# Four-layer transformer with retention, sparse attention and memory on 256 tokens

A Trainium2 kernel in Tile, and a series of changes to it. Each change is traced through the code, then its result is given.

The kernel runs the layers on two tiles of 128 rows; each layer is a feed-forward block, a mixer (retention, `dsa` or `nsa`, each with attention to a memory), an output projection and a second feed-forward block. Weight units are fetched by DMA into `raw` slots, split into `hi` and `lo` float32r halves, and multiplied in three passes by `mm3` into PSUM banks. The generator of each row tile issues the projections, while attention groups and `y_turn` calls wait as closures in `queue[t]`; each `tick` pops up to `self.rate` entries (initially 1) per queue, in order. In `nsa`, three branches (compressed, and the two key sets of `attention`) add their gated results into the heads of `y`, and `y_turn` transposes blocks of 128 columns of `y` into new `sh`/`sl` tiles for the output projection. Semaphores are generated from the traced accesses, and each tile takes one of its tag's slots at its first write.

## The inputs

The reference program's inputs, by name, type and shape:

~~~text
x: float32 [1, 256, 1024]
mem: float32 [1, 256, 1024]
ffn_norm: float32 [4, 2, 1024]
ffn_w_gate: float32 [4, 2, 1024, 2816]
ffn_w_up: float32 [4, 2, 1024, 2816]
ffn_w_down: float32 [4, 2, 2816, 1024]
mix_norm: float32 [4, 1024]
w_out: float32 [4, 1024, 1024]
mem_norm: float32 [4, 1024]
mem_w_kv: float32 [4, 1024, 512]
mem_qn: float32 [4, 64]
mem_kn: float32 [4, 64]
ret_w_in: float32 [2, 1024, 2560]
dsa_w_in: float32 [1, 1024, 1736]
dsa_qn: float32 [1, 64]
dsa_kn: float32 [1, 64]
nsa_w_in: float32 [1, 1024, 2596]
nsa_qn: float32 [1, 64]
nsa_kn: float32 [1, 3, 64]
nsa_cmp_pos_k: float32 [1, 32, 64]
nsa_cmp_pos_v: float32 [1, 32, 64]
nsa_cmp_wk: float32 [1, 32, 64, 64]
nsa_cmp_wv: float32 [1, 32, 64, 64]
~~~

## The kernel

This version passes the check below. Parts that the changes do not touch are left out, as marked.

~~~python
from contextlib import ExitStack
import numpy as np
import concourse.bass as bass
import concourse.tile as tile
from concourse import mybir
F32 = mybir.dt.float32
F32R = mybir.dt.float32r
BF = mybir.dt.bfloat16
AF = mybir.ActivationFunctionType
OP = mybir.AluOpType
AX = mybir.AxisListType
PSUM = bass.MemoryType.PSUM
DEPTH = 4
NEG = -1.0e30
GONE = -3.0e38
EPS = 1e-6
FFN_ORDER = [("g", 0), ("g", 1), ("g", 2), ("g", 3), ("d", 0), ("g", 4), ("g", 5), ("d", 1),
             ("g", 6), ("g", 7), ("d", 2), ("g", 8), ("g", 9), ("d", 3), ("g", 10), ("d", 5), ("d", 4)]
C_CS, C_TRI, C_GI, C_DK, C_CM, C_ANY, C_CCS, C_BM = 0, 256, 384, 390, 396, 524, 525, 653
C_N = 657
B_ID, B_NEG, B_TRI, B_CMP = 0, 128, 256, 512
B_N = 542
def constants():
    f = np.zeros((128, C_N), np.float32)
    inv = np.float32(10000.0) ** (-np.arange(32, dtype=np.float32) / np.float32(32))
    def cs(pos):
        ang = (pos.astype(np.float32)[:, None] * inv[None, :]).astype(np.float64)
        c, s = np.cos(ang), np.sin(ang)
        return np.concatenate([c, c, -s, s], axis=1)
    p = np.arange(128)
    for t in range(2):
        f[:, C_CS + 128 * t:C_CS + 128 * (t + 1)] = cs(p + 128 * t)
    f[:60, C_CCS:C_CCS + 128] = cs(np.repeat(31 + 16 * np.arange(15), 4))
    f[:60, C_BM:C_BM + 4] = np.tile(np.arange(4), 15)[:, None] == np.arange(4)
# ... lines 35 to 43 left out
    b[:, B_TRI + 128:B_TRI + 256] = p[None, :] > p[:, None]
    for t in range(2):
        b[:, B_CMP + 15 * t:B_CMP + 15 * t + 15] = (31 + 16 * np.arange(15))[None, :] > (p + 128 * t)[:, None]
    return f, b.astype(mybir.dt.np(BF))
HALVES = 9
WAIT = {"rq": 2, "rk": 3, "mq": 1, "dq": 1, "ik": 3, "dk": 4, "iq": 1, "nk": 3, "h": 2, "mkv": 4, "m0": 2, "m1": 1,
        "z": 1, "ck": 3, "cv": 4, "g": 2}
FLIP, BACK = (9, 9, 9), 8
CMPAT, MEMAT = (0, 1), (1, 2)
TURNS = [[6, 7, 0, 1], [2, 3, 4, 5]]
WARM = 9
A1, A2, A4 = 12, 13, 9
BANKS = {"A": ("A", 4), "B": ("B", 2), "C": ("C", 2)}
CHUNK_DECAY = [float(np.exp(128 * np.log(1.0 - 2.0 ** (-5.0 - h)))) for h in range(6)]
class Net:
    def __init__(self, ctx, tc, a, layers):
        self.tc, self.nc, self.a = tc, tc.nc, a
        self.layers = layers
        def pool(name, **k):
            return ctx.enter_context(tc.tile_pool(name=name, bufs=1, **k))
        self.cp, self.wp, self.ap, self.sp = pool("const"), pool("weights"), pool("act"), pool("small")
        self.ps = pool("psum", space=PSUM)
        self.units, self.raw, self.parts = [], {}, {}
        self.n_fetch = self.n_split = 0
        self.seq, self.due, self.queue, self.rate, self.memkv = [], [], [[], []], 1, {}
        self.st, self.splits = [{}, {}], []
        self.plan()
    def t4(self, shape, name, dt=F32):
        return self.ap.tile(shape, dt, name=name, tag="a4", bufs=A4)
    def t2(self, shape, name, dt=F32):
        return self.ap.tile(shape, dt, name=name, tag="a2", bufs=A2)
    def t1(self, shape, name, dt=F32):
        return self.ap.tile(shape, dt, name=name, tag="a1", bufs=A1)
    def ts(self, n, name):
        if n <= 16:
            return self.sp.tile([128, n], F32, name=name, tag="s16", bufs=40)
        return self.sp.tile([128, n], F32, name=name, tag="s60", bufs=5)
    def bank(self, name, kind):
        tag, bufs = BANKS[kind]
        return self.ps.tile([128, 512], F32, name=name, tag=tag, bufs=bufs)
    def pA(self, name):
        return [self.bank(f"{name}{b}", "A") for b in range(2)]
    def pB(self, name):
        return self.bank(name, "B")
    def pC(self, name):
        return self.bank(name, "C").rearrange("p (a b) -> p a b", a=4)
    def plan(self):
        a = self.a
        def ffn(i, j):
            for kind, u in FFN_ORDER:
                if kind == "g":
                    self.units.append(("w", [a["gu"][i, j, u, 0], a["gu"][i, j, u, 1]], None))
                elif u < 5:
                    self.units.append(("w", [a["dn"][i, j, 2 * u], a["dn"][i, j, 2 * u + 1]], None))
                else:
                    self.units.append(("w", [a["dn"][i, j, 10]], None))
        def memory(i):
            self.units.append(("w", [a["memT"]], None))
            self.units.append(("w", [a["mkv"][i, 0], a["mkv"][i, 1]], i))
            self.seq.append((len(self.units) - 2, 2))
        def both(n, first=0):
            self.seq += [(n, first), (n, 1 - first)]
        for j, i in enumerate(self.layers):
            n = len(self.units)
            ffn(i, 0)
            for u in range(n, len(self.units)):
                both(u)
            if j == 0:
                memory(i)
            kind = i % 3
            names = {0: ["ret"] * 5, 1: ["dsa0", "dsa1", "dsa2", "dsa2"],
                     2: ["nsa0", "nsa0", "nsa0", "nsa1", "nsa2", "nsa3"]}[kind]
            seen = {}
            for x, n in enumerate(names):
                u = seen[n] = seen.get(n, -1) + 1
                w = a[n]
                idx = (i // 3, u) if n == "ret" else (u,)
                self.units.append(("w", [w[idx + (0,)], w[idx + (1,)]], None))
                both(len(self.units) - 1, x >= FLIP[kind])
            if j + 1 < len(self.layers):
                memory(self.layers[j + 1])
            for u in range(2):
                self.units.append(("w", [a["wout"][i, u, 0], a["wout"][i, u, 1]], None))
            n = len(self.units)
            f = int(len(names) > FLIP[kind])
            self.seq += [(n - 2, f), (n - 1, f), (n - 2, 1 - f), (n - 1, 1 - f)]
            ffn(i, 1)
            for u in range(n, len(self.units)):
                both(u, f if u - n < BACK else 0)
    def fetch(self):
        u = self.n_fetch
        if u >= len(self.units):
            return
        self.n_fetch += 1
        self.raw[u] = []
        for ap in self.units[u][1]:
            n = ap.shape[1]
            r = self.wp.tile([128, n], F32, name="raw", tag="raw", bufs=3)
            if u == 0:
                self.nc.sync.dma_start(r[:, :n // 2], ap[:, :n // 2])
                self.nc.sync.dma_start(r[:, n // 2:], ap[:, n // 2:])
            else:
                self.nc.sync.dma_start(r, ap)
            self.raw[u].append(r)
    def split(self):
        nc, u = self.nc, self.n_split
        if u >= len(self.units):
            return
        self.n_split += 1
        self.parts[u] = []
        gain = self.units[u][2]
        def quarter(b, r, q):
            n = r.shape[1]
            hi = self.wp.tile([128, n // 2], F32R, name="hi", tag="hi", bufs=HALVES)
            lo = self.wp.tile([128, n // 2], F32R, name="lo", tag="lo", bufs=HALVES)
# ... lines 159 to 173 left out
    def split_some(self, n, upto=-1):
        while self.splits and (n > 0 or self.splits[0][0] <= upto):
            self.splits.pop(0)[1]()
            n -= 1
    def advance(self):
        self.fetch()
        self.split()
    def mm3(self, out, ah, al, bh, bl, start, stop):
        mm = self.nc.tensor.matmul
        mm(out, ah, bh, start=start, stop=False)
        mm(out, ah, bl, start=False, stop=False)
        mm(out, al, bh, start=False, stop=stop)
    def project(self, out, s, u, order=range(8)):
        pr = self.parts[u]
        n = pr[0][0].shape[1] // 2
        order = list(order)
        for i, k in enumerate(order):
            wh, wl = pr[k // 2]
            c = slice(k % 2 * n, k % 2 * n + n)
            self.mm3(out[:, :n], s[0][:, k], s[1][:, k], wh[:, c], wl[:, c], i == 0, i == len(order) - 1)
            if i == 3:
                self.tick()
        return n
    def tick(self):
        due, self.due = self.due, []
        for n, fn in due:
            if n <= 1:
                fn()
            else:
                self.due.append((n - 1, fn))
        self.split_some(1 if len(self.splits) < 9 else 2)
        for q in self.queue:
            for _ in range(self.rate):
                if q:
                    q.pop(0)()
    def later(self, n, fn):
        self.due.append((n, fn))
    def flush(self, t):
        due, self.due = self.due, []
        for _, fn in due:
            fn()
        while self.queue[t]:
            self.queue[t].pop(0)()
    def rsqrt(self, ss, n, mul, add, name, rows=128):
        nc = self.nc
        m = self.ts(n, name + "_m")
        nc.gpsimd.tensor_scalar(m[:rows], ss, mul, add, op0=OP.mult, op1=OP.add)
        r = self.ts(n, name)
        nc.gpsimd.tensor_tensor(r[:rows], m[:rows], self.neghalf[:rows, :n], op=OP.pow)
        return r
    def norm_half(self, t, g, b, st):
        nc = self.nc
        if b == 0:
            st["s"] = (self.ap.tile([128, 8, 128], F32R, name=f"sh{t}", bufs=1),
                       self.ap.tile([128, 8, 128], F32R, name=f"sl{t}", bufs=1))
        hi, lo = st["s"]
        p = self.pC("pT")
        for k in range(4):
            c = 4 * b + k
            nc.tensor.transpose(p[:, k], self.X[t][:, c * 128:(c + 1) * 128], self.ident)
        for k in range(4):
            c = 4 * b + k
# ... lines 236 to 239 left out
    def norm_stats(self, t, st):
# ... lines 241 to 249 left out
        st["n"] = (st["s"], r, rh, r2)
    def rope(self, dst, src, cs, heads, name, dup=0):
        nc = self.nc
        c, s = cs
        n = heads * 64
        a = (self.t2 if n > 256 else self.t1)([128, heads, 64], name + "_a")
        b = (self.t2 if n > 256 else self.t1)([128, heads, 64], name + "_b")
        shp = [128, heads, 64]
        v = src.rearrange("p (h d) -> p h d", d=64)
        bc = lambda x, w: x[:, None, :].to_broadcast([128, heads, w])
        nc.vector.tensor_mul(a, v, bc(c, 64))
        nc.vector.tensor_mul(b[:, :, :32], v[:, :, 32:], bc(s[:, :32], 32))
        nc.vector.tensor_mul(b[:, :, 32:], v[:, :, :32], bc(s[:, 32:], 32))
        return a, b
    def head_sq(self, src, heads, scale, name):
        nc = self.nc
        n = heads * 64
        sq = (self.t2 if n > 256 else self.t1)([128, heads, 64], name + "_sq")
        nc.scalar.activation(sq.rearrange("p h d -> p (h d)"), src, AF.Square, scale=scale)
        ss = self.ts(heads, name + "_ss")
        nc.vector.tensor_reduce(ss, sq, axis=AX.X, op=OP.add)
        return ss
    def turn(self, dst, srcs, eng, rows=128):
        nc = self.nc
        p = self.pC("pT")
        for k, s in enumerate(srcs):
            nc.tensor.transpose(p[:, k, :rows], s, self.ident[:rows, :rows])
        if eng == "act":
            nc.scalar.activation(dst, p[:, :len(srcs), :rows], AF.Copy)
        else:
            nc.vector.tensor_copy(dst, p[:, :len(srcs), :rows])
    def group(self, nk, heads, mask, scale, values, out, name):
        nc = self.nc
        nh = len(heads)
        m = nh // 2
        nch = nk // 128
        k = {}
        def weights():
            S = k["S"] = self.pA(name + "_s")
            Sv = [x[:, :m * nk].rearrange("p (m k) -> p m k", k=nk) for x in S]
            for b in range(2):
                if mask is not None:
                    n = mask.shape[1]
                    nc.tensor.matmul(Sv[b][:, :, nk - n:], self.cb[:, B_NEG:B_NEG + 128],
                                     mask[:, None, :].to_broadcast([128, m, n]), start=True, stop=True)
                for h in range(b, nh, 2):
                    nc.tensor.matmul(Sv[b][:, h // 2], heads[h][0](), heads[h][1], start=mask is None, stop=True,
                                     skip_group_check=mask is not None)
            mx = self.ts(nh, "mx")
            nb = self.ts(nh, "nb")
            swap = lambda x: x.rearrange("p (m b) -> p b m", b=2)
            P = k["P"] = self.t4([128, nh, nk], name + "_p")
            for b in range(2):
                nc.vector.tensor_reduce(swap(mx)[:, b], Sv[b], axis=AX.X, op=OP.max)
                nc.vector.scalar_tensor_tensor(swap(nb)[:, b], swap(mx)[:, b], -1.0, swap(scale)[:, b],
                                               op0=OP.mult, op1=OP.mult)
                for h in range(b, nh, 2):
                    nc.scalar.activation(P[:, h], Sv[b][:, h // 2], AF.Exp, bias=nb[:, h:h + 1],
                                         scale=scale[:, h:h + 1])
        def products():
            P = k["P"]
            items = [(h, c) for b in range(2) for h in range(b, nh, 2) for c in range(nch)]
            O = k["S"][0][:, :nh * 65].rearrange("p (h d) -> p h d", d=65)
            for g in range(0, len(items), 4):
                it = items[g:g + 4]
                PT = self.t2([128, 4, 128], name + "_pt")
                self.turn(PT[:, :len(it)], [P[:, h, c * 128:(c + 1) * 128] for h, c in it],
                          "act" if (g // 4) % 2 else "dve")
                for j, (h, c) in enumerate(it):
                    nc.tensor.matmul(O[:, h], PT[:, j], values(c, h), start=c == 0, stop=c == nch - 1)
            den = self.ts(nh, "den")
            nc.vector.reciprocal(den, O[:, :, 64])
            out(O, den)
        return weights, products
    def push_groups(self, t, groups):
        q = self.queue[t]
        for i, (w, p) in enumerate(groups):
            q.append(w)
            if i:
                q.append(groups[i - 1][1])
        q.append(groups[-1][1])
    def y_turn(self, t, ops, y, ks):
        nc = self.nc
        if not ops:
            ops["s"] = (self.ap.tile([128, 8, 128], F32R, name=f"sh{t}", bufs=1),
                        self.ap.tile([128, 8, 128], F32R, name=f"sl{t}", bufs=1))
        st = ops["s"]
        p = self.pC("pT")
        for i, k in enumerate(ks):
            nc.tensor.transpose(p[:, i], y[:, k * 128:(k + 1) * 128], self.ident)
        i = 0
        while i < len(ks):
            j = i + 1
            while j < len(ks) and ks[j] == ks[j - 1] + 1:
                j += 1
            d = slice(ks[i], ks[i] + j - i)
            nc.scalar.activation(st[0][:, d], p[:, i:j], AF.Copy)
            nc.vector.tensor_sub(st[1][:, d], p[:, i:j], st[0][:, d].bitcast(F32))
            i = j
    def mem_chain(self):
        for i in self.layers:
            um = yield
            self.mem_kv(i, um, um + 1)
    def mem_kv(self, i, um, uw):
# ... lines 354 to 356 left out
        V = self.t2([128, 2, 4, 65], "mV")
        self.memkv[i] = kT, V
        nc.gpsimd.memset(V[:, :, :, 64:65], 1.0)
        class Stationary:
            def __init__(self, tiles, c):
                self.t, self.c = [x.rearrange("p (k m) -> p k m", k=4) for x in tiles], c
            def __getitem__(self, key):
                return self.t[key[1] // 4][:, key[1] % 4, self.c]
        for m in range(2):
# ... lines 366 to 368 left out
            r = self.rmem[m]
            k0 = self.t1([128, 4, 64], "mk0")
            nc.scalar.activation(k0.rearrange("p h d -> p (h d)"), p[:, :256], AF.Copy, scale=r)
            nc.scalar.activation(V[:, m, :, :64], p[:, 256:].rearrange("p (h d) -> p h d", d=64),
                                 AF.Copy, scale=r)
            sq = self.t1([128, 4, 64], "mksq")
            nc.gpsimd.tensor_tensor(sq, k0, k0, op=OP.mult)
            ss = self.ts(4, "mss")
            nc.vector.tensor_reduce(ss, sq, axis=AX.X, op=OP.add)
            rk = self.rsqrt(ss, 4, 1.0 / 64, EPS, "mrk")
            k1 = self.t1([128, 4, 64], "mk1")
            nc.gpsimd.tensor_tensor(k1, k0, rk[:, :, None].to_broadcast([128, 4, 64]), op=OP.mult)
            def turn(k1=k1, c=c):
                pt = self.pC("pT")
                for j in range(2):
                    nc.tensor.transpose(pt[:, j], k1[:, 2 * j:2 * j + 2].rearrange("p h d -> p (h d)"), self.ident)
                nc.scalar.activation(kT[:, :, c], pt[:, :2], AF.Copy, scale=self.mqk[:, i:i + 1])
            self.later(WAIT["mkv"], turn)
            self.tick()
    def mem_query(self, t, i, src, r, y):
        nc = self.nc
        q = self.t1([128, 256], "mq")
        nc.scalar.activation(q, src, AF.Copy, scale=r)
        ss = self.head_sq(src, 4, r, "mq")
        sc = self.rsqrt(ss, 4, 1.0, 64 * EPS, "msc")
        qT = self.t1([128, 2, 128], "mqT")
        self.later(WAIT["mq"], lambda: self.turn(qT, [q[:, :128], q[:, 128:]], "dve"))
        kT, V = self.memkv[i]
        e = lambda h: slice(h % 2 * 64, h % 2 * 64 + 64)
        heads = [(lambda h=h: qT[e(h), h // 2], kT[e(h), h // 2]) for h in range(4)]
        def out(O, den):
            nc.vector.tensor_mul(y[:, 768:].rearrange("p (h d) -> p h d", d=64), O[:, :, :64],
                                 den[:, :, None].to_broadcast([128, 4, 64]))
        return self.group(256, heads, None, sc, lambda c, h: V[:, c, h], out, "mem")
    def retention(self, t, ops, i, nrm):
        nc, L = self.nc, self.L
        s, r, rh, r2 = nrm
        y = self.t4([128, 1024], f"y{t}")
        cst = self.cf
        que = self.queue[t]
        f = self.ts(6, "rf")
        nc.gpsimd.tensor_scalar(f, cst[:, C_GI:C_GI + 6], r, None, op0=OP.mult)
# ... lines 411 to 416 left out
        cs = self.cs(t)
        flat = lambda x: x.rearrange("p h d -> p (h d)")
        u = yield
        p = self.pB("p0")
        self.project(p, s, u)
        q = self.t2([128, 6, 64], "rq")
        a, b = self.rope(None, p[:, :384], cs, 6, "rrq")
        nc.vector.tensor_add(q, a, b)
# ... lines 425 to 439 left out
        A = self.t4([128, 2, 3, 128], "rA")
        def inner():
            S = self.pA("rs")
# ... lines 443 to 465 left out
        def outer():
            O = self.pA("ro")
# ... lines 468 to 497 left out
            for h in range(6):
                nc.scalar.activation(on[:, h], Ov(h), AF.Identity, bias=bi[:, h:h + 1], scale=sc[:, h:h + 1])
        que.append(outer)
        que.append(lambda: nc.vector.tensor_mul(y[:, :256], onf[:, :256], sg[:, :256]))
        u = yield
        p = self.pB("p4")
        self.project(p, s, u)
        nc.scalar.activation(th, p, AF.Tanh, scale=rh)
        nc.vector.scalar_tensor_tensor(sg[:, 256:], th, 1.0, p, op0=OP.add, op1=OP.mult)
        def last():
            nc.vector.tensor_mul(y[:, 256:768], onf[:, 256:], sg[:, 256:])
            self.y_turn(t, ops, y, [2, 3, 4, 5])
        que += [lambda: self.y_turn(t, ops, y, [6, 7, 0, 1]), last]
    def queries(self, t, p, r, cs, sc, z, qT):
        nc = self.nc
        ss = self.head_sq(p[:, :384], 6, r, "dq")
        rq = self.rsqrt(ss, 6, 1.0, 64 * EPS, "dq")
        nc.gpsimd.tensor_scalar(sc[:, 6 * z:6 * z + 6], rq, r, None, op0=OP.mult)
        q = self.t2([128, 6, 64], "dq")
        a, b = self.rope(None, p[:, :384], cs, 6, "dq")
        nc.vector.tensor_add(q, a, b)
        qt = self.t2([128, 3, 128], "dqT")
        qT.append(qt)
        flat = lambda x: x.rearrange("p h d -> p (h d)")
        self.later(WAIT["dq"], lambda: self.turn(qt, [flat(q[:, 2 * j:2 * j + 2]) for j in range(3)], "act"))
    def dsa(self, t, ops, i, nrm):
        nc, L = self.nc, self.L
        s, r, rh, r2 = nrm
        que = self.queue[t]
        nk = 128 * (t + 1)
        y = self.t4([128, 1024], f"y{t}")
        flat = lambda x: x.rearrange("p h d -> p (h d)")
        if t == 0:
            L["ikT"] = self.t1([128, 256], "ikT")
            L["kT"] = self.t1([128, 256], "kT")
            L["v"] = self.t1([128, 2, 65], "dv")
            nc.gpsimd.memset(L["v"][:, :, 64:65], 1.0)
        u = yield
        p = self.pB("p0")
        self.project(p, s, u)
        ab = lambda x: x.to_broadcast([128, 2, 64])
        a, b = self.rope(None, p[:, 0:64], self.cs(t), 1, "ik")
        ik0 = self.t1([128, 1, 64], "ik0")
        nc.vector.tensor_add(ik0, a, b)
        ik = self.t1([128, 2, 64], "ik")
        nc.vector.tensor_scalar(ik, ab(ik0), r, None, op0=OP.mult)
        ss = self.head_sq(p[:, 64:128], 1, r, "dk")
# ... lines 545 to 573 left out
        def score(h0):
            S = self.pA("is")
            Sv = [x[:, :2 * nk].rearrange("p (m k) -> p m k", k=nk) for x in S]
            rel = self.t4([128, 2, 2, nk], "rel")
            for b in range(2):
# ... lines 579 to 582 left out
                nc.scalar.activation(rel[:, b], Sv[b], AF.Relu)
            for h in range(h0, h0 + 4):
                nc.vector.scalar_tensor_tensor(acc[:, :nk], rel[:, h % 2, (h - h0) // 2], iw[:, h:h + 1],
                                               acc[:, :nk], op0=OP.mult, op1=OP.add)
        def select():
            for _ in range(8):
                m8 = self.ts(8, "m8")
                nc.vector.max(m8, acc[:, :nk])
                nc.vector.match_replace(acc[:, :nk], in_to_replace=m8, in_values=acc[:, :nk], imm_value=GONE)
            nc.vector.scalar_tensor_tensor(unsel[:, :nk], acc[:, :nk], GONE,
                                           self.cb[:, B_TRI + 256 - nk:B_TRI + 256],
                                           op0=OP.not_equal, op1=OP.max)
        que += [lambda: score(0), lambda: score(4), select]
        mask = unsel[:, :nk]
        sc = self.ts(12, "dsc")
        qT = []
        for z in range(2):
            u = yield
            p = self.pB("p2")
            self.project(p, s, u)
            self.queries(t, p, r, L["qcs"][t], sc, z, qT)
        steps = [[0, 1, 2, 3], [4, 5, 6, 7], [8, 9, 10, 11]] if t else [list(range(6)), list(range(6, 12))]
        groups = []
        e = lambda h: slice(h % 2 * 64, h % 2 * 64 + 64)
        for hs in steps:
            heads = [(lambda h=h: qT[h // 6][e(h), h % 6 // 2], L["kT"][e(h), :nk]) for h in hs]
            def out(O, den, hs=hs):
                nc.vector.tensor_mul(
                    y[:, hs[0] * 64:hs[-1] * 64 + 64].rearrange("p (h d) -> p h d", d=64), O[:, :, :64],
                    den[:, :, None].to_broadcast([128, len(hs), 64]))
                self.y_turn(t, ops, y, list(range(hs[0] // 2, hs[-1] // 2 + 1)))
            groups.append(self.group(nk, heads, mask, sc[:, hs[0]:hs[-1] + 1], lambda c, h: L["v"][:, c], out, "dsa"))
        que.append(lambda: self.y_turn(t, ops, y, [6, 7]))
        self.push_groups(t, groups)
    def nsa(self, t, ops, i, nrm):
        nc, L = self.nc, self.L
        s, r, rh, r2 = nrm
        que = self.queue[t]
        nk = 128 * (t + 1)
        nb = 15 if t else 7
        nr = 4 * nb
        y = self.t4([128, 1024], f"y{t}")
        flat = lambda x: x.rearrange("p h d -> p (h d)")
        cst = self.cf
        u = yield
        if t == 0:
            L["z"] = [self.t4([128, 16, 15, 4], f"z{c}") for c in "kv"]
            L["cw"] = self.wp.tile([128, 2048], F32, name="raw", tag="raw", bufs=3)
# ... lines 631 to 642 left out
        W = {}
        def blocks(c):
            pt = self.pC("pT")
            for g in range(4):
                nc.tensor.transpose(pt[:, g], kc[:, c, g].rearrange("p a d -> p (a d)"), self.ident)
            for l2 in range(2):
                e = slice(64 * l2, 64 * l2 + 64)
                for half in range(2):
                    m0 = 1 if (half and not t) else 0
                    m1 = 7 if (t and not half) else 8
                    n0 = m0 + 8 * t - half
                    n = m1 - m0
                    src = pt[e].rearrange("p g (m l o) -> p l m g o", l=8, o=2)[:, :, m0:m1, :, l2]
                    pos = self.cpos[c][e, 8 * half:8 * half + 8]
                    nc.vector.tensor_tensor(
                        L["z"][c][e, 8 * half:8 * half + 8, n0:n0 + n], src,
                        pos[:, :, None, None].to_broadcast([64, 8, n, 4]), op=OP.add)
        def conv(c, kv):
            pc = self.pC("pT").rearrange("p a b -> p (a b)")
            for lp in range(16):
                nc.tensor.matmul(pc[:60, :64], L["z"][c][:, lp].rearrange("p n g -> p (n g)"), cw[:, c, lp],
                                 start=lp == 0, stop=lp == 15)
            nc.scalar.activation(kv, pc[:60, :64], AF.Copy)
        def compress_k():
            cm = self.t2([128, 512], "cm")[:60]
            kv, sq, ka, kb, kk = cm[:, :64], cm[:, 128:192], cm[:, 192:256], cm[:, 256:320], cm[:, 320:448]
# ... lines 669 to 678 left out
            nc.vector.tensor_scalar(kk.rearrange("p (a d) -> p a d", a=2),
                                    ka[:, None, :].to_broadcast([60, 2, 64]), rc[:60], None, op0=OP.mult)
        def compress_v():
            vv = self.t1([128, 64], "cv")[:60]
            conv(1, vv)
            nc.vector.tensor_mul(bd[:60], vv[:, None, :].to_broadcast([60, 4, 64]),
                                 cst[:60, C_BM:C_BM + 4, None].to_broadcast([60, 4, 64]))
            self.turn(ckT[:, None, :60], [W["kk"]], "dve", rows=60)
# ... lines 687 to 692 left out
        if t == 0:
            L["kT"] = self.t4([128, 4, 256], "nkT")
            L["v"] = [self.t2([128, 2, 4, 65], f"nv{c}") for c in "sw"]
            for v in L["v"]:
                nc.gpsimd.memset(v[:, :, :, 64:65], 1.0)
# ... lines 698 to 702 left out
        nc.gpsimd.tensor_scalar(rr, rk, r, None, op0=OP.mult)
        k = self.t2([128, 8, 64], "nk")
        for b_ in range(2):
            a, b = self.rope(None, p[:, 256 * b_:256 * b_ + 256], L["kcs"][b_][t], 4, "nk")
            nc.vector.tensor_add(k[:, 4 * b_:4 * b_ + 4], a, b)
        kn = self.t2([128, 8, 64], "nkn")
        nc.gpsimd.tensor_tensor(kn, k, rr[:, :, None].to_broadcast([128, 8, 64]), op=OP.mult)
        self.later(WAIT["nk"], lambda: self.turn(L["kT"][:, :, t * 128:t * 128 + 128],
                                        [flat(kn[:, 2 * j:2 * j + 2]) for j in range(4)], "act"))
        u = yield
        p = self.pB("p4")
        self.project(p, s, u)
        for b_ in range(2):
            nc.scalar.activation(L["v"][b_][:, t, :, :64],
                                 p[:, 256 * b_:256 * b_ + 256].rearrange("p (g d) -> p g d", d=64), AF.Copy, scale=r)
        sc = self.ts(12, "nsc")
        qT = []
        Q = lambda h: qT[h // 6][h % 2 * 64:h % 2 * 64 + 64, h % 6 // 2]
        mask = self.cb[:, B_TRI + 128:B_TRI + 256]
        state = {"seen": set()}
        def add(O, w, h0, n):
            i = h0
            while i < h0 + n:
                j = i + 1
                while j < h0 + n and (j in state["seen"]) == (i in state["seen"]):
                    j += 1
                m = j - i
                a, b = O[:, i - h0:j - h0], w[:, i - h0:j - h0, None].to_broadcast([128, m, 64])
                yv = y[:, i * 64:j * 64]
                if i in state["seen"]:
                    tmp = (self.t2 if m > 4 else self.t1)([128, m, 64], "otmp")
                    nc.vector.tensor_mul(tmp, a, b)
                    nc.gpsimd.tensor_tensor(yv, yv, flat(tmp), op=OP.add)
                else:
                    nc.vector.tensor_mul(yv.rearrange("p (h d) -> p h d", d=64), a, b)
                    state["seen"] |= set(range(i, j))
                i = j
        def attention(*parts):
            heads, cols = [], []
            for b_, h0, n in parts:
                for h in range(h0, h0 + n):
                    heads.append((lambda h=h: Q(h), L["kT"][h % 2 * 64:h % 2 * 64 + 64, 2 * b_ + h % 4 // 2, :nk]))
                    cols.append((b_, h % 4))
            if len(parts) == 1:
                scl = sc[:, parts[0][1]:parts[0][1] + parts[0][2]]
            else:
                scl = self.ts(len(heads), "nsc2")
                n = 0
                for b_, h0, m in parts:
                    nc.gpsimd.tensor_copy(scl[:, n:n + m], sc[:, h0:h0 + m])
                    n += m
            def out(O, den):
                w = self.ts(len(heads), "gw")
                n = 0
                for b_, h0, m in parts:
                    g0 = 12 * (1 + b_) + h0
                    nc.vector.tensor_mul(w[:, n:n + m], den[:, n:n + m], gt[:, g0:g0 + m])
                    add(O[:, n:n + m, :64], w[:, n:n + m], h0, m)
                    n += m
            return self.group(nk, heads, mask, scl, lambda c, h: L["v"][cols[h][0]][:, c, cols[h][1]], out, "nsa")
        def cmp_products():
            P, S, den = W["P"], W["S"], W["den"]
            PT = self.t2([128, 3, 128], "cpt")
            pp = self.pC("pT")
            for j in range(3):
                nc.tensor.transpose(pp[:nr, j], P[:, j].rearrange("p n g -> p (n g)"), self.ident)
            nc.scalar.activation(PT[:nr], pp[:nr, :3], AF.Copy)
            for j in range(3):
                nc.tensor.matmul(S[j // 2][:, j % 2 * 256:j % 2 * 256 + 256], PT[:nr, j], flat(bd)[:nr],
                                 start=True, stop=True)
            for h0, n in ((0, 6), (6, 2), (8, 4)):
                O = S[h0 // 8][:, h0 % 8 * 64:(h0 % 8 + n) * 64].rearrange("p (h d) -> p h d", d=64)
                add(O, den[:, h0:h0 + n], h0, n)
        def cmp_weights():
            S = W["S"] = self.pA("cs")
            Sv = [x[:, :6 * nb].rearrange("p (m n) -> p m n", n=nb) for x in S]
            mx = self.ts(12, "cmx")
            mxv = mx.rearrange("p (m b) -> p b m", b=2)
            for b in range(2):
                nc.tensor.matmul(Sv[b], self.cb[:, B_NEG:B_NEG + 128],
                                 self.cb[:, None, B_CMP + 15 * t:B_CMP + 15 * t + nb].to_broadcast([128, 6, nb]),
                                 start=True, stop=True)
                for h in range(b, 12, 2):
                    e = slice(b * 64, b * 64 + 64)
                    nc.tensor.matmul(Sv[b][:, h // 2], Q(h),
                                     ckT[e, :nr].rearrange("p (n g) -> p g n", g=4)[:, h % 4],
                                     start=False, stop=True, skip_group_check=True)
                nc.vector.tensor_reduce(mxv[:, b], Sv[b], axis=AX.X, op=OP.max)
            D = self.t1([128, 3, nb, 4], "cd")
            for b in range(2):
                for g in range(2):
                    nc.vector.tensor_sub(D[:, :, :, 2 * g + b],
                                         Sv[b].rearrange("p (r g) n -> p g r n", g=2)[:, g],
                                         mx.rearrange("p (r g) -> p g r", g=4)[:, 2 * g + b, :, None]
                                         .to_broadcast([128, 3, nb]))
            nc.gpsimd.tensor_tensor(D, D, sc.rearrange("p (r o g) -> p r o g", r=3, o=1)
                                    .to_broadcast([128, 3, nb, 4]), op=OP.mult)
            P = W["P"] = self.t1([128, 3, nb, 4], "cp")
            nc.scalar.activation(P.rearrange("p r n g -> p (r n g)"), D.rearrange("p r n g -> p (r n g)"), AF.Exp)
            den = W["den"] = self.ts(12, "cden")
            nc.vector.tensor_reduce(den.rearrange("p (r g) -> p r g", g=4), P.rearrange("p r n g -> p r g n"),
                                    axis=AX.X, op=OP.add)
            nc.vector.reciprocal(den, den)
            nc.vector.tensor_mul(den, den, gt[:, :12])
        for z in range(2):
            u = yield
            p = self.pB("p1")
            self.project(p, s, u)
            if not z:
                gt = self.ts(36, "gt")
                nc.scalar.activation(gt, p[:, 384:420], AF.Tanh, scale=rh)
                nc.gpsimd.tensor_scalar(gt, gt, 0.5, 0.5, op0=OP.mult, op1=OP.add)
                if not t:
                    nc.gpsimd.tensor_scalar(gt[:, :12], gt[:, :12], cst[:, C_ANY:C_ANY + 1], None, op0=OP.mult)
            self.queries(t, p, r, L["qcs"][t], sc, z, qT)
            h = 6 * z
            que += [lambda: None] * WAIT["g"]
            if t:
                gs = [attention((0, h, 4)), attention((1, h, 4)), attention((0, h + 4, 2), (1, h + 4, 2))]
            else:
                gs = [attention((0, h, 6)), attention((1, h, 6))]
            if z:
                gs.insert(CMPAT[t], (cmp_weights, cmp_products))
            self.push_groups(t, gs)
        u = yield
        p = self.pB("p0")
        self.project(p, s, u)
        mem = self.mem_query(t, i, p[:, :256], r, y)
        k = min(MEMAT[t], len(que))
        que[k:k] = mem
        que += [lambda ks=ks: self.y_turn(t, ops, y, ks) for ks in TURNS]
    def cs(self, t):
        c = self.cf[:, C_CS + 128 * t:C_CS + 128 * (t + 1)]
        return c[:, :64], c[:, 64:]
    def layer_consts(self, i):
        nc = self.nc
        kind = i % 3
        self.L = {}
        if kind == 0:
            return
        n = 2 if kind == 1 else 4
        ga = self.t4([128, n, 2, 64], "ga")
        nc.gpsimd.dma_start(ga.rearrange("p a b d -> p (a b d)"), self.a["dgain" if kind == 1 else "ngain"])
        m = 3 if kind == 2 else 2
        tab = self.ap.tile([128, 3, 2, 2, 64], F32, name="tab", bufs=1)
        def table(dst, g, base, rows):
            b = base.rearrange("p (c d) -> p c d", c=2)
            nc.gpsimd.tensor_tensor(dst, b, ga[:rows, g], op=OP.mult)
# ... lines 851 to 854 left out
        self.L["qcs"] = pick(0)
        if kind == 1:
            self.L["kcs"] = pick(1)
        else:
            self.L["kcs"] = [pick(1), pick(2)]
            ct = self.L["ccs"] = self.t1([128, 2, 64], "ct")
# ... lines 861 to 866 left out
    def ffn(self, t, g, st):
        nc = self.nc
        H, acc, nd = {}, None, 0
        X = self.X[t]
        for kind, ui in FFN_ORDER:
            u = yield
            if not H:
                s, r, rh, r2 = st["n"]
            if kind == "g":
                p = self.pB("pg")
                self.project(p, s, u)
                th = self.t1([128, 256], "th")
                nc.scalar.activation(th, p[:, :256], AF.Tanh, scale=rh)
                nc.vector.scalar_tensor_tensor(th, th, 1.0, p[:, :256], op0=OP.add, op1=OP.mult)
                h = self.t1([128, 256], "h")
                nc.vector.scalar_tensor_tensor(h, th, r2, p[:, 256:], op0=OP.mult, op1=OP.mult)
                hl = H[ui] = self.t2([128, 2, 2, 128], "hT", F32R)
                def turn(h=h, hl=hl):
                    c = self.pC("pT")
                    for k in range(2):
                        nc.tensor.transpose(c[:, k], h[:, k * 128:k * 128 + 128], self.ident)
                    nc.scalar.activation(hl[:, 0], c[:, :2], AF.Copy)
                    nc.vector.tensor_sub(hl[:, 1], c[:, :2], hl[:, 0].bitcast(F32))
                self.later(WAIT["h"], turn)
            else:
                pr = self.parts[u]
                if acc is None:
                    acc = self.pA("acc")
                nk = len(pr)
                for cb in range(2):
                    for k in range(nk):
                        hl = H[2 * ui + k // 2]
                        wh, wl = pr[k]
                        o = cb * 512
                        self.mm3(acc[cb], hl[:, 0, k % 2], hl[:, 1, k % 2], wh[:, o:o + 512], wl[:, o:o + 512],
                                 nd == 0 and k == 0, nd == 5 and k == nk - 1)
                    if nd == 5:
                        xs = X[:, cb * 512:cb * 512 + 512]
                        nc.vector.scalar_tensor_tensor(xs, acc[cb], 0.25, xs, op0=OP.mult, op1=OP.add)
                        if g is None:
                            nc.scalar.dma_start(self.a["out"][t * 128:(t + 1) * 128, cb * 512:cb * 512 + 512], xs)
                        else:
                            self.norm_half(t, g, cb, st)
                    if cb == 0:
                        self.tick()
                nd += 1
        if g is not None:
            self.norm_stats(t, st)
    def chain(self, t):
        nc = self.nc
        X = self.X[t]
# ... lines 918 to 942 left out
    def run(self):
        nc, a = self.nc, self.a
        cp = self.cp
        self.X = [cp.tile([128, 1024], F32, name=f"x{t}") for t in range(2)]
        self.cf = cp.tile([128, C_N], F32, name="cf")
        self.cb = cp.tile([128, B_N], BF, name="cb")
        self.ident = cp.tile([128, 128], F32, name="ident")
        self.gains = cp.tile([128, 16, 8], F32, name="gains")
        self.neghalf = cp.tile([128, 12], F32, name="neghalf")
# ... lines 952 to 954 left out
        warm = cp.tile([128, 512], BF, name="warm")
# ... lines 956 to 974 left out
        mq = cp.tile([128, 2, 4], F32, name="mqk")
        nc.gpsimd.dma_start(mq.rearrange("p a b -> p (a b)"), a["mqk"])
        late = []
        def memory():
            self.mqk = cp.tile([128, 4], F32, name="mqkp")
            nc.gpsimd.tensor_tensor(self.mqk, mq[:, 0], mq[:, 1], op=OP.mult)
            self.rmem = []
            for m in range(2):
                x = self.t4([128, 1024], "memx")
                nc.gpsimd.dma_start(x, a["mem"][m * 128:(m + 1) * 128])
                ss = self.ts(1, "memss")
                nc.scalar.activation(x, x, AF.Square, accum_out=ss)
                mm = self.ts(1, "memm")
                nc.gpsimd.tensor_scalar(mm, ss, 1.0 / 1024, EPS, op0=OP.mult, op1=OP.add)
                r = cp.tile([128, 1], F32, name=f"rmem{m}")
                nc.gpsimd.tensor_tensor(r, mm, self.neghalf[:, :1], op=OP.pow)
                self.rmem.append(r)
# ... lines 992 to 1005 left out
def units_of(w, cols):
    lead = w.shape[:-2]
    n = w.shape[-1] // cols
    z = w.reshape(lead + (2, 4, 128, n, cols))
    m = len(lead)
    z = z.transpose(tuple(range(m)) + (m + 3, m, m + 2, m + 1, m + 4))
    return z.reshape(lead + (n, 2, 128, 4 * cols))
# ... lines 1013 to 1055 left out
    def gain_rows(rows):
        r = np.concatenate([np.concatenate([x, x[32:], x[:32]]) for x in rows])
        return np.broadcast_to(r[None], (128, r.shape[0]))
# ... lines 1059 to 1068 left out
def build(nc, arrays, layers=range(DEPTH)):
    a = {n: nc.dram_tensor(n, v.shape, mybir.dt.from_np(v.dtype), kind="ExternalInput").ap()
         for n, v in arrays.items()}
    a["out"] = nc.dram_tensor("out", (256, 1024), F32, kind="ExternalOutput").ap()
    with tile.TileContext(nc) as tc:
        with ExitStack() as ctx:
            Net(ctx, tc, a, list(layers)).run()
# ... lines 1076 to 1084 left out
~~~

## The check

Each version is built for the chip and then run in the instruction-level simulator with its race detector on. The run must end, and the outputs must be finite and agree with the reference within bounds. A version can fail by a data race (a PSUM bank conflict among them), a semaphore race, a deadlock, NaN or inf, wrong values, a read of memory that it has not written, or a refusal by the build. The simulator fills memory that was never written with NaN and refuses most reads of bytes that still belong to an earlier tile. Tile gives a tile its slot at its first write; tiles of one tag take their slots in the order in which the code first writes them, while other ready work may be reordered; a deadlock over slots is found when the kernel is built.

## Change 1, to the kernel above

~~~diff
--- before.py
+++ after.py
@@ -48,9 +48,7 @@
 HALVES = 9
 WAIT = {"rq": 2, "rk": 3, "mq": 1, "dq": 1, "ik": 3, "dk": 4, "iq": 1, "nk": 3, "h": 2, "mkv": 4, "m0": 2, "m1": 1,
         "z": 1, "ck": 3, "cv": 4, "g": 2}
-FLIP, BACK = (9, 9, 9), 8
-CMPAT, MEMAT = (0, 1), (1, 2)
-TURNS = [[6, 7, 0, 1], [2, 3, 4, 5]]
+CMPAT, MEMAT = (1, 1), (1, 2)
 WARM = 9
 A1, A2, A4 = 12, 13, 9
 BANKS = {"A": ("A", 4), "B": ("B", 2), "C": ("C", 2)}
@@ -101,8 +99,8 @@
             self.units.append(("w", [a["memT"]], None))
             self.units.append(("w", [a["mkv"][i, 0], a["mkv"][i, 1]], i))
             self.seq.append((len(self.units) - 2, 2))
-        def both(n, first=0):
-            self.seq += [(n, first), (n, 1 - first)]
+        def both(n):
+            self.seq += [(n, 0), (n, 1)]
         for j, i in enumerate(self.layers):
             n = len(self.units)
             ffn(i, 0)
@@ -114,22 +112,21 @@
             names = {0: ["ret"] * 5, 1: ["dsa0", "dsa1", "dsa2", "dsa2"],
                      2: ["nsa0", "nsa0", "nsa0", "nsa1", "nsa2", "nsa3"]}[kind]
             seen = {}
-            for x, n in enumerate(names):
+            for n in names:
                 u = seen[n] = seen.get(n, -1) + 1
                 w = a[n]
                 idx = (i // 3, u) if n == "ret" else (u,)
                 self.units.append(("w", [w[idx + (0,)], w[idx + (1,)]], None))
-                both(len(self.units) - 1, x >= FLIP[kind])
+                both(len(self.units) - 1)
             if j + 1 < len(self.layers):
                 memory(self.layers[j + 1])
             for u in range(2):
                 self.units.append(("w", [a["wout"][i, u, 0], a["wout"][i, u, 1]], None))
             n = len(self.units)
-            f = int(len(names) > FLIP[kind])
-            self.seq += [(n - 2, f), (n - 1, f), (n - 2, 1 - f), (n - 1, 1 - f)]
+            self.seq += [(n - 2, 0), (n - 1, 0), (n - 2, 1), (n - 1, 1)]
             ffn(i, 1)
             for u in range(n, len(self.units)):
-                both(u, f if u - n < BACK else 0)
+                both(u)
     def fetch(self):
         u = self.n_fetch
         if u >= len(self.units):
@@ -719,25 +716,24 @@
         qT = []
         Q = lambda h: qT[h // 6][h % 2 * 64:h % 2 * 64 + 64, h % 6 // 2]
         mask = self.cb[:, B_TRI + 128:B_TRI + 256]
-        state = {"seen": set()}
+        state = {"done": False, "turns": [], "seen": set()}
+        def turned(ks):
+            if state["done"]:
+                self.y_turn(t, ops, y, ks)
+            else:
+                state["turns"] += ks
         def add(O, w, h0, n):
-            i = h0
-            while i < h0 + n:
-                j = i + 1
-                while j < h0 + n and (j in state["seen"]) == (i in state["seen"]):
-                    j += 1
-                m = j - i
-                a, b = O[:, i - h0:j - h0], w[:, i - h0:j - h0, None].to_broadcast([128, m, 64])
-                yv = y[:, i * 64:j * 64]
-                if i in state["seen"]:
-                    tmp = (self.t2 if m > 4 else self.t1)([128, m, 64], "otmp")
-                    nc.vector.tensor_mul(tmp, a, b)
-                    nc.gpsimd.tensor_tensor(yv, yv, flat(tmp), op=OP.add)
-                else:
-                    nc.vector.tensor_mul(yv.rearrange("p (h d) -> p h d", d=64), a, b)
-                    state["seen"] |= set(range(i, j))
-                i = j
-        def attention(*parts):
+            yv = y[:, h0 * 64:(h0 + n) * 64]
+            y3 = yv.rearrange("p (h d) -> p h d", d=64)
+            wb = w[:, :, None].to_broadcast([128, n, 64])
+            if h0 not in state["seen"]:
+                state["seen"].add(h0)
+                nc.vector.tensor_mul(y3, O, wb)
+            else:
+                tmp = (self.t2 if n > 4 else self.t1)([128, n, 64], "otmp")
+                nc.vector.tensor_mul(tmp, O, wb)
+                nc.gpsimd.tensor_tensor(yv, yv, flat(tmp), op=OP.add)
+        def attention(parts, full):
             heads, cols = [], []
             for b_, h0, n in parts:
                 for h in range(h0, h0 + n):
@@ -759,6 +755,8 @@
                     nc.vector.tensor_mul(w[:, n:n + m], den[:, n:n + m], gt[:, g0:g0 + m])
                     add(O[:, n:n + m, :64], w[:, n:n + m], h0, m)
                     n += m
+                if full:
+                    turned(full)
             return self.group(nk, heads, mask, scl, lambda c, h: L["v"][cols[h][0]][:, c, cols[h][1]], out, "nsa")
         def cmp_products():
             P, S, den = W["P"], W["S"], W["den"]
@@ -770,9 +768,12 @@
             for j in range(3):
                 nc.tensor.matmul(S[j // 2][:, j % 2 * 256:j % 2 * 256 + 256], PT[:nr, j], flat(bd)[:nr],
                                  start=True, stop=True)
-            for h0, n in ((0, 6), (6, 2), (8, 4)):
-                O = S[h0 // 8][:, h0 % 8 * 64:(h0 % 8 + n) * 64].rearrange("p (h d) -> p h d", d=64)
-                add(O, den[:, h0:h0 + n], h0, n)
+            for b, (h0, n) in enumerate(((0, 8), (8, 4))):
+                tmp = self.t2([128, n, 64], "ctmp")
+                nc.vector.tensor_mul(tmp, S[b][:, :n * 64].rearrange("p (h d) -> p h d", d=64),
+                                     den[:, h0:h0 + n, None].to_broadcast([128, n, 64]))
+                yv = y[:, h0 * 64:(h0 + n) * 64]
+                nc.gpsimd.tensor_tensor(yv, yv, flat(tmp), op=OP.add)
         def cmp_weights():
             S = W["S"] = self.pA("cs")
             Sv = [x[:, :6 * nb].rearrange("p (m n) -> p m n", n=nb) for x in S]
@@ -818,19 +819,24 @@
             h = 6 * z
             que += [lambda: None] * WAIT["g"]
             if t:
-                gs = [attention((0, h, 4)), attention((1, h, 4)), attention((0, h + 4, 2), (1, h + 4, 2))]
+                gs = [attention([(0, h, 4)], None), attention([(1, h, 4)], None),
+                      attention([(0, h + 4, 2), (1, h + 4, 2)], [3, 4, 5] if z else None)]
             else:
-                gs = [attention((0, h, 6)), attention((1, h, 6))]
+                gs = [attention([(0, h, 6)], None), attention([(1, h, 6)], [3, 4, 5] if z else None)]
             if z:
                 gs.insert(CMPAT[t], (cmp_weights, cmp_products))
             self.push_groups(t, gs)
         u = yield
         p = self.pB("p0")
         self.project(p, s, u)
+        state["done"] = True
         mem = self.mem_query(t, i, p[:, :256], r, y)
         k = min(MEMAT[t], len(que))
         que[k:k] = mem
-        que += [lambda ks=ks: self.y_turn(t, ops, y, ks) for ks in TURNS]
+        que.append(lambda: self.y_turn(t, ops, y, [6, 7, 0, 1]))
+        que.append(lambda: self.y_turn(t, ops, y, [2]))
+        if state["turns"]:
+            que.append(lambda: self.y_turn(t, ops, y, state["turns"]))
     def cs(self, t):
         c = self.cf[:, C_CS + 128 * t:C_CS + 128 * (t + 1)]
         return c[:, :64], c[:, 64:]
~~~

The change keys `add` on `h0` alone, makes `cmp_products` always accumulate into `y`, sets `CMPAT` to `(1, 1)`, and turns columns 3 to 5 from `out` or `state["turns"]`. Two things are to be checked: whether columns 3 to 5 are turned exactly once, after their last write, and whether every head's columns of `y` are first written before `cmp_products` adds to them, for both `t`.

With `z` = 1 only the last group of `gs` carries `[3, 4, 5]`, so `turned(full)` runs once per tile. Before `state["done"] = True` it fills `state["turns"]`, and one `y_turn` is appended; afterwards `out` turns the columns itself. `CMPAT[t]` = 1 puts `cmp_products` ahead of that last group's products in the queue. Columns 3 to 5 are turned once, after their last write.

For `t` = 0, `(0, 6, 6)` has its products before `cmp_products`, and `z` = 0 covers heads 0 to 5, so all twelve heads are written. For `t` = 1 the queue is `(0, 6, 4)`, `cmp_products`, `(1, 6, 4)`, then the two-part group. Only heads 0 to 9 are written when `cmp_products` runs.

Its second trip, `(8, 4)`, executes `nc.gpsimd.tensor_tensor(yv, yv, flat(tmp), op=OP.add)` on columns 512 to 767 of `y1`. Columns 640 to 767 were never written and still carry bytes of an earlier `a4` tile, so the read is refused. Later, 10 is not in `state["seen"]`, so the last group would also overwrite the compressed term; that comes after the read.

Verdict: it reads memory that it has not written, or goes out of bounds.

Result: the version read memory that it had not written, or went out of bounds.

~~~text
RuntimeError: Attempt to read data for sbuf tensor y1_10119 (id: 1790) accessed memory that's potentially conflicting with
  - kc_10217 (line 70, 
~~~

## Change 2, to the kernel above

~~~diff
--- before.py
+++ after.py
@@ -804,6 +804,25 @@
                                     axis=AX.X, op=OP.add)
             nc.vector.reciprocal(den, den)
             nc.vector.tensor_mul(den, den, gt[:, :12])
+        def cmp_products():
+            P, S, den = W["P"], W["S"], W["den"]
+            PT = self.t2([128, 3, 128], "cpt")
+            pp = self.pC("pT")
+            for j in range(3):
+                nc.tensor.transpose(pp[:nr, j], P[:, j].rearrange("p n g -> p (n g)"), self.ident)
+            nc.scalar.activation(PT[:nr], pp[:nr, :3], AF.Copy)
+            for j in range(3):
+                nc.tensor.matmul(S[j // 2][:, j % 2 * 256:j % 2 * 256 + 256], PT[:nr, j], flat(bd)[:nr],
+                                 start=True, stop=True)
+            for b, (h0, n) in enumerate(((0, 8), (8, 4))):
+                nc.vector.tensor_mul(y[:, h0 * 64:(h0 + n) * 64].rearrange("p (h d) -> p h d", d=64),
+                                     S[b][:, :n * 64].rearrange("p (h d) -> p h d", d=64),
+                                     den[:, h0:h0 + n, None].to_broadcast([128, n, 64]))
+        self.later(WAIT["z"], lambda: blocks(0))
+        self.later(WAIT["z"] + 1, lambda: blocks(1))
+        if t:
+            self.later(WAIT["ck"], compress_k)
+            self.later(WAIT["cv"], compress_v)
         for z in range(2):
             u = yield
             p = self.pB("p1")
~~~

The change adds a second `cmp_products` to `nsa` that writes its result directly into `y`, and schedules `blocks`, `compress_k` and `compress_v` with `later` at that point. Two things are to be checked: whether the direct write to `y` leaves every branch's contribution and `state["seen"]` consistent, and whether these scheduled calls find `kc`, `cw` and `L["z"]` valid and leave their results right.

`gs.insert(CMPAT[t], (cmp_weights, cmp_products))` runs inside the `z` loop, after the second `def` has rebound the name, so the new function is queued. Its `nc.vector.tensor_mul(y[:, h0 * 64:(h0 + n) * 64]...` stores heads 0 to 7 and 8 to 11 without reading `y` or touching `state["seen"]`.

For `t` = 0, `CMPAT[0]` = 0: `(0, 0, 6)` and `(1, 0, 6)` have already summed into heads 0 to 5, and both terms are overwritten. Heads 6 to 11 are still unseen, so `(0, 6, 6)` stores over their compressed term. For `t` = 1, heads 0 to 9 lose what was summed before, and heads 10 and 11 lose the compressed term. Each of heads 0 to 11 of `y` lacks at least one branch.

A slot is released only after all traced accesses, so the added calls read live tiles. `blocks` fills positions 0 to 14 of `L["z"]` over the two tiles by plain stores. Waits of 1, 2, 3 and 4 ticks keep both `blocks` calls ahead of `compress_k` and `compress_v`, and `conv` starts at `lp == 0`. That place is harmless; the lost branches give wrong values.

Verdict: it gives wrong values.

Result: the version gave wrong values.

~~~text
output 0 (1, 256, 1024): relative error 2.661e-01 (under 2e-2 is asked for); farthest at (0, 127, 975): 0.8650264739990234 for 10.604963302612305
~~~

## Change 3, to the kernel above

~~~diff
--- before.py
+++ after.py
@@ -48,9 +48,7 @@
 HALVES = 9
 WAIT = {"rq": 2, "rk": 3, "mq": 1, "dq": 1, "ik": 3, "dk": 4, "iq": 1, "nk": 3, "h": 2, "mkv": 4, "m0": 2, "m1": 1,
         "z": 1, "ck": 3, "cv": 4, "g": 2}
-FLIP, BACK = (9, 9, 9), 8
-CMPAT, MEMAT = (0, 1), (1, 2)
-TURNS = [[6, 7, 0, 1], [2, 3, 4, 5]]
+CMPAT, MEMAT = (0, 0), (1, 2)
 WARM = 9
 A1, A2, A4 = 12, 13, 9
 BANKS = {"A": ("A", 4), "B": ("B", 2), "C": ("C", 2)}
@@ -101,8 +99,8 @@
             self.units.append(("w", [a["memT"]], None))
             self.units.append(("w", [a["mkv"][i, 0], a["mkv"][i, 1]], i))
             self.seq.append((len(self.units) - 2, 2))
-        def both(n, first=0):
-            self.seq += [(n, first), (n, 1 - first)]
+        def both(n):
+            self.seq += [(n, 0), (n, 1)]
         for j, i in enumerate(self.layers):
             n = len(self.units)
             ffn(i, 0)
@@ -114,22 +112,21 @@
             names = {0: ["ret"] * 5, 1: ["dsa0", "dsa1", "dsa2", "dsa2"],
                      2: ["nsa0", "nsa0", "nsa0", "nsa1", "nsa2", "nsa3"]}[kind]
             seen = {}
-            for x, n in enumerate(names):
+            for n in names:
                 u = seen[n] = seen.get(n, -1) + 1
                 w = a[n]
                 idx = (i // 3, u) if n == "ret" else (u,)
                 self.units.append(("w", [w[idx + (0,)], w[idx + (1,)]], None))
-                both(len(self.units) - 1, x >= FLIP[kind])
+                both(len(self.units) - 1)
             if j + 1 < len(self.layers):
                 memory(self.layers[j + 1])
             for u in range(2):
                 self.units.append(("w", [a["wout"][i, u, 0], a["wout"][i, u, 1]], None))
             n = len(self.units)
-            f = int(len(names) > FLIP[kind])
-            self.seq += [(n - 2, f), (n - 1, f), (n - 2, 1 - f), (n - 1, 1 - f)]
+            self.seq += [(n - 2, 0), (n - 1, 0), (n - 2, 1), (n - 1, 1)]
             ffn(i, 1)
             for u in range(n, len(self.units)):
-                both(u, f if u - n < BACK else 0)
+                both(u)
     def fetch(self):
         u = self.n_fetch
         if u >= len(self.units):
@@ -719,25 +716,27 @@
         qT = []
         Q = lambda h: qT[h // 6][h % 2 * 64:h % 2 * 64 + 64, h % 6 // 2]
         mask = self.cb[:, B_TRI + 128:B_TRI + 256]
-        state = {"seen": set()}
+        state = {"done": False, "turns": [], "seen": set()}
+        def turned(ks):
+            if state["done"]:
+                self.y_turn(t, ops, y, ks)
+            else:
+                state["turns"] += ks
         def add(O, w, h0, n):
-            i = h0
-            while i < h0 + n:
-                j = i + 1
-                while j < h0 + n and (j in state["seen"]) == (i in state["seen"]):
-                    j += 1
-                m = j - i
-                a, b = O[:, i - h0:j - h0], w[:, i - h0:j - h0, None].to_broadcast([128, m, 64])
-                yv = y[:, i * 64:j * 64]
-                if i in state["seen"]:
-                    tmp = (self.t2 if m > 4 else self.t1)([128, m, 64], "otmp")
-                    nc.vector.tensor_mul(tmp, a, b)
-                    nc.gpsimd.tensor_tensor(yv, yv, flat(tmp), op=OP.add)
-                else:
-                    nc.vector.tensor_mul(yv.rearrange("p (h d) -> p h d", d=64), a, b)
-                    state["seen"] |= set(range(i, j))
-                i = j
-        def attention(*parts):
+            yv = y[:, h0 * 64:(h0 + n) * 64]
+            y3 = yv.rearrange("p (h d) -> p h d", d=64)
+            wb = w[:, :, None].to_broadcast([128, n, 64])
+            hs = set(range(h0, h0 + n))
+            old = hs <= state["seen"]
+            assert old or not hs & state["seen"]
+            state["seen"] |= hs
+            if not old:
+                nc.vector.tensor_mul(y3, O, wb)
+            else:
+                tmp = (self.t2 if n > 4 else self.t1)([128, n, 64], "otmp")
+                nc.vector.tensor_mul(tmp, O, wb)
+                nc.gpsimd.tensor_tensor(yv, yv, flat(tmp), op=OP.add)
+        def attention(parts, full):
             heads, cols = [], []
             for b_, h0, n in parts:
                 for h in range(h0, h0 + n):
@@ -759,6 +758,8 @@
                     nc.vector.tensor_mul(w[:, n:n + m], den[:, n:n + m], gt[:, g0:g0 + m])
                     add(O[:, n:n + m, :64], w[:, n:n + m], h0, m)
                     n += m
+                if full:
+                    turned(full)
             return self.group(nk, heads, mask, scl, lambda c, h: L["v"][cols[h][0]][:, c, cols[h][1]], out, "nsa")
         def cmp_products():
             P, S, den = W["P"], W["S"], W["den"]
@@ -818,19 +819,24 @@
             h = 6 * z
             que += [lambda: None] * WAIT["g"]
             if t:
-                gs = [attention((0, h, 4)), attention((1, h, 4)), attention((0, h + 4, 2), (1, h + 4, 2))]
+                gs = [attention([(0, h, 4)], None), attention([(1, h, 4)], None),
+                      attention([(0, h + 4, 2), (1, h + 4, 2)], [3, 4, 5] if z else None)]
             else:
-                gs = [attention((0, h, 6)), attention((1, h, 6))]
+                gs = [attention([(0, h, 6)], None), attention([(1, h, 6)], [3, 4, 5] if z else None)]
             if z:
                 gs.insert(CMPAT[t], (cmp_weights, cmp_products))
             self.push_groups(t, gs)
         u = yield
         p = self.pB("p0")
         self.project(p, s, u)
+        state["done"] = True
         mem = self.mem_query(t, i, p[:, :256], r, y)
         k = min(MEMAT[t], len(que))
         que[k:k] = mem
-        que += [lambda ks=ks: self.y_turn(t, ops, y, ks) for ks in TURNS]
+        que.append(lambda: self.y_turn(t, ops, y, [6, 7, 0, 1]))
+        que.append(lambda: self.y_turn(t, ops, y, [2]))
+        if state["turns"]:
+            que.append(lambda: self.y_turn(t, ops, y, state["turns"]))
     def cs(self, t):
         c = self.cf[:, C_CS + 128 * t:C_CS + 128 * (t + 1)]
         return c[:, :64], c[:, 64:]
~~~

The change makes `add` treat each span of heads as wholly seen or wholly new under an assertion, sets `CMPAT` to `(0, 0)`, and turns columns 3 to 5 through `turned`. Two things are to be checked: whether every span passed to `add` is uniformly seen or unseen in the order the queue runs, and whether columns 3 to 5 are turned exactly once, after their last write.

The queue holds all `z` = 0 entries before those of `z` = 1. For `t` = 0 the spans reach `add` as heads 0-5 new, then 0-5 old. `CMPAT` of 0 puts `cmp_products` ahead of the other `z` = 1 products: 0-5 old, 6-7 new, 8-11 new. Then `(0, 6, 6)` and `(1, 6, 6)` find 6-11 wholly old.

For `t` = 1 the order is 0-3 new, 0-3 old, 4-5 new, 4-5 old; then the compressed spans 0-5 old, 6-7 new, 8-11 new; then 6-9 old twice and 10-11 old twice. No span is mixed, so the assertion holds, and each head is stored once and accumulated twice.

`full` is set only on the last group of `z` = 1, whose products stand behind `cmp_products` and every other writer of heads 6 to 11; `mem` writes only from column 768 on. `turned` runs once there: if `state["done"]` is still false the list is appended later by `if state["turns"]:`, otherwise `out` turns it at once, after its own `add` calls. Blocks 3 to 5 are turned exactly once and complete.

Verdict: it passes the check.

Result: the version passed the check.

## Change 4, on top of change 3

~~~diff
--- before.py
+++ after.py
@@ -758,8 +758,6 @@
                     nc.vector.tensor_mul(w[:, n:n + m], den[:, n:n + m], gt[:, g0:g0 + m])
                     add(O[:, n:n + m, :64], w[:, n:n + m], h0, m)
                     n += m
-                if full:
-                    turned(full)
             return self.group(nk, heads, mask, scl, lambda c, h: L["v"][cols[h][0]][:, c, cols[h][1]], out, "nsa")
         def cmp_products():
             P, S, den = W["P"], W["S"], W["den"]
~~~

The change removes from `out` in `attention` the two lines that pass `full` to `turned`. Two things are to be checked: whether the `y_turn` calls that `nsa` issues cover all eight column blocks of `y`, and whether every part of the `ops["s"]` tiles that the output projection reads has been written for this layer.

In the version it starts from, `nsa` reaches `y_turn` through `turned` and through three appends at its end. The deleted lines held the only call of `turned`, so `state["turns"]` keeps its initial `[]` and the append under `if state["turns"]:` is skipped. What remains is `[6, 7, 0, 1]` and `[2]`. Blocks 3, 4 and 5 of `y`, which hold heads 6 to 11, are never turned.

The first `y_turn` finds `ops` empty and makes new `sh{t}` and `sl{t}` tiles of eight blocks with `bufs=1`. `norm_half` makes tiles of the same names, so the new pair occupies the bytes of the normalized input. The two calls write slices 6:8, 0:2 and 2:3 only.

The output projection contracts over all eight blocks, `s[0][:, k]` being the `ah` operand of each `mm3` in `project`. `self.seq` places `(n - 2, 0)` before the entries of tile 1, so `sh0` is read first. Its blocks 3 to 5 were not written for this layer and still belong to the earlier `sh0`, so the read is refused; on a chip, stale activations would enter the product.

Verdict: it reads memory that it has not written, or goes out of bounds.

Result: the version read memory that it had not written, or went out of bounds.

~~~text
RuntimeError: Attempt to read data for sbuf tensor sh0_11479 (id: 2044) accessed memory that's potentially conflicting with
  - sh0_9970 (line 224, 
~~~

## Change 5, on top of change 3

~~~diff
--- before.py
+++ after.py
@@ -726,11 +726,8 @@
             yv = y[:, h0 * 64:(h0 + n) * 64]
             y3 = yv.rearrange("p (h d) -> p h d", d=64)
             wb = w[:, :, None].to_broadcast([128, n, 64])
-            hs = set(range(h0, h0 + n))
-            old = hs <= state["seen"]
-            assert old or not hs & state["seen"]
-            state["seen"] |= hs
-            if not old:
+            if h0 not in state["seen"]:
+                state["seen"].add(h0)
                 nc.vector.tensor_mul(y3, O, wb)
             else:
                 tmp = (self.t2 if n > 4 else self.t1)([128, n, 64], "otmp")
~~~

The change makes `add` decide between writing and accumulating by looking up and recording only `h0` in `state["seen"]`, in place of the whole span. Two things are to be checked: whether an `h0` found in the set means all `n` heads of that span are already written in `y`, and whether an `h0` not found means none of them holds a contribution yet.

For `t` = 1 the `z` = 0 groups leave `state["seen"]` at {0, 4}, with heads 0 to 5 written. `CMPAT[1]` is 0, so `cmp_products` is the first of the `z` = 1 products: span `(0, 6)` finds 0, and all six heads are written; `(6, 2)` and `(8, 4)` store and record 6 and 8. Then `(0, 6, 4)` and `(1, 6, 4)` find 6, with heads 6 and 7 stored by one span and 8 and 9 by the other. For `t` = 0, `(0, 6, 6)` finds 6 with heads 6 to 11 all stored. A found `h0` always has its whole span written.

The last group of `t` = 1 calls `add` with `h0` = 10. The set is {0, 4, 6, 8}, although `(8, 4)` has already stored the compressed term in heads 8 to 11. The lookup fails, and `nc.vector.tensor_mul(y3, O, wb)` overwrites heads 10 and 11; the second part, `(1, 10, 2)`, then accumulates.

Columns 640 to 767 of `y1` keep two of three branches. Everything read is written and finite, so rows 128 to 255 come out with wrong values.

Verdict: it gives wrong values.

Result: the version gave wrong values.

~~~text
output 0 (1, 256, 1024): relative error 7.962e-02 (under 2e-2 is asked for); farthest at (0, 244, 261): -1.291010856628418 for -6.586123943328857
~~~
